# A change to a kernel

A Trainium2 kernel in raw Bass. Each change is traced through the code before it is run; then its result is given, and at the end why.

## The inputs

From the reference program:

~~~python
D_MODEL = 1024
BATCH = 1
SEQ = 256
DEPTH = 1
D_MIX = D_MODEL
ATTN_HEADS = 8
HEAD_DIM = 64
D_ATTN = ATTN_HEADS * HEAD_DIM
CONV_GROUPS = 8
D_CONV = D_MIX - D_ATTN
CONV_WIDTH = 3
IDX_HEADS = 8
IDX_DIM = 64
MAX_TOPK = 256
Q_BLOCK = 128
PEER_HEADS = 8
PEER_KEYS = 128
PEER_EXPERTS = PEER_KEYS * PEER_KEYS
PEER_HALF = 128
PEER_QDIM = 2 * PEER_HALF
PEER_TOPK = 16
EPS = 1e-6
SPLITS = [D_ATTN, D_ATTN, D_ATTN, D_CONV, D_CONV, D_CONV, IDX_HEADS * IDX_DIM, IDX_DIM, IDX_HEADS]
D_IN = sum(SPLITS)
DEPTH_2 = 2
N_Q_HEADS = 8
N_KV_HEADS = 2
ATTN_WIDTH = N_Q_HEADS * HEAD_DIM
KV_WIDTH = N_KV_HEADS * HEAD_DIM
WINDOW = 128
ATTN_BLOCK = 128
GMLP_GROUPS = 4
GMLP_GROUP_DIM = 128
GMLP_WIDTH = GMLP_GROUPS * GMLP_GROUP_DIM
CHUNK = 128
SPLITS_2 = (ATTN_WIDTH, KV_WIDTH, KV_WIDTH, ATTN_WIDTH,
          GMLP_WIDTH, GMLP_WIDTH, GMLP_WIDTH, D_MODEL, D_MODEL)
IN_WIDTH = sum(SPLITS_2)
ALPHA = (2 * DEPTH_2) ** 0.25
BETA = (8 * DEPTH_2) ** -0.25
LN_EPS = 1e-5
def setup_inputs(seed=0):
    out = dict(first_inputs(seed))
    for name, value in second_inputs(seed + 1).items():
        if name != "x":
            out[name + "_2"] = value
    return out
def setup_inputs(seed=0):
    import zlib
    import numpy as np
    out = dict(_drawn_inputs(seed))
    spreads = {}
    factors = {'norm2_w': 3.552,
     'q_norm_w': 8.0,
     'k_norm_w': 8.0,
     'conv_b': 8.0,
     'attn_out_norm_w': 4.049,
     'conv_out_norm_w': 4.512,
     'b_in_2': 8.0,
     'attn_sinks_2': 58.396,
     'gmlp_ln_g_2': 64.0,
     'gmlp_ln_b_2': 64.0,
     'b_spatial_2': 29.177,
     'b_out_2': 3.041}
    for name, (base, spread) in spreads.items():
        noise = np.random.default_rng([zlib.crc32(name.encode()), seed]).standard_normal(out[name].shape)
        drawn = base * np.exp(spread * noise) if base else spread * noise
        out[name] = __import__('jax').numpy.asarray(drawn.astype(out[name].dtype))
    for name, factor in factors.items():
        out[name] = (out[name] * factor).astype(out[name].dtype)
    return out
~~~

## The kernel

This version passes the check below. Parts that the changes do not touch are left out, as marked.

~~~python
from collections import namedtuple
from contextlib import ExitStack
import concourse.bass as bass
from concourse import mybir
ALU = mybir.AluOpType
ACT = mybir.ActivationFunctionType
AX = mybir.AxisListType.X
F32 = mybir.dt.float32
F32R = mybir.dt.float32r
I32 = mybir.dt.int32
U32 = mybir.dt.uint32
P = 128
T = 256
NT = T // P
D = 1024
KC = D // P
HEADS, DH = 8, 64
HC = HEADS * DH // P
TOPK = 64
IDX_SCALE = (64 ** -0.5) * (8 ** -0.5)
ATT_SCALE = DH ** -0.5
EXPERT_HEADS, KEYS, PICKS = 8, 128, 16
LAYERS = 2
ALPHA = (2 * LAYERS) ** 0.25
RMS_EPS, LN_EPS = 1e-6, 1e-5
LOW = -3.0e38
MASKED = -1.0e30
RING = 4
PRING = 4
WUNIT = KC * 256
WPIECE = KC * P
ADA_RING = 5
ADA_TILES = 6 * D // P
ROWS = 8
U_LEAD = 3
ROUTE_AT = 8
N1W, N2W, B_ADA, CONV_W, CONV_B, ATT_W, CNV_W, Q_W, K_W, COLS = 0, 8, 16, 64, 76, 80, 84, 88, 89, 90
BQ, BK, BUG, BZG, BZA, BGA, BGG, BOUT, LNG, LNB, LCOLS = 0, 4, 5, 9, 13, 17, 25, 33, 41, 49, 57
RV, RVG, RSP, LROWS = 0, 128, 640, 1152
def halves(name, n=512, chunks=KC, width=256):
    return [(name, at, min(width, n - at), chunks) for at in range(0, n, width)]
UNITS_1 = halves("iq") + [("idx", 0, 136, KC)]
# ... lines 43 to 45 left out
MIX_UNITS = len(UNITS_1)
def queries_of(h):
    return ("wq", h * 2 * KEYS, 2 * KEYS, KC)
def keys_of(h):
    return ("sub", h * 2 * KEYS, 4 * KEYS, 1)
PARKED = (2, 3, 4)
# ... lines 52 to 57 left out
def pieces(units):
    out, place = [], 0
    for n, (name, at, width, chunks) in enumerate(units):
        for j in range(width // P):
            out.append(Piece(n, j * P, chunks, place))
            place += 1
        place += name == "idx"
    return out, -(-place // PRING) * PRING
ADA_AFTER = {3: range(16, 21), 6: (21, 22), 7: (23, 24), 8: (25, 26), 9: (27, 28), 18: range(29, 34), 22: range(40, 48)}
ADA_AFTER_PARKED = range(34, 40)
PIECES_1, SPAN_1 = pieces(UNITS_1[:MIX_UNITS])
PIECES_2, SPAN_2 = pieces(UNITS_2)
LO_1 = "p" * 21 + "d" * 16
HI_2 = "paap" + "a" * 10 + "pa" * 4 + "a" * 40
LO_2 = "p" + "d" * 37 + "p" * 20 + "d" * 4
assert len(LO_1) == len(PIECES_1) and len(LO_2) == len(PIECES_2)
def starts(units):
    at = [0]
    for _, _, width, chunks in units:
        at.append(at[-1] + width * chunks)
    return at
AT_1, AT_2 = starts(ALL_UNITS_1), starts(UNITS_2)
SHARED = 6
EARLY_HEADS = 6
ROUTE_STEPS = 24
LAYER_STEPS = 32
assert N2 % RING == 0
def head1(h):
    return 2 * (h % 4) + h // 4
class Chain:
    def __init__(self, eng, sem, spare=None):
        self.eng, self.sem, self.base, self.n, self.spare = eng, sem, 0, 0, spare
    def mark(self, ins):
        self.n += 1
        ins.then_inc(self.sem, 1)
    def wait(self, back=0):
        self.eng.wait_ge(self.sem, self.base + self.n - back)
        if self.spare is not None:
            self.eng.sem_inc(self.spare)
    def link(self, ins):
        self.mark(ins)
        self.wait()
    def enter(self, i, per):
        self.start = self.base + self.n
        self.base, self.n, self.per = i * per + self.start, 0, per
    def leave(self, trips):
        assert self.n == self.per, (self.n, self.per)
        self.base, self.n, self.spare = self.start + trips * self.per, 0, None
def build(nc, a, out):
    ctx = ExitStack()
    with ctx:
        def sb(name, shape, dt=F32):
            return ctx.enter_context(nc.sbuf_tensor(name, shape, dt))
        def sem(name):
            return ctx.enter_context(nc.semaphore(name))
        wring = sb("wring", [P, RING, WUNIT])
        whi = sb("whi", [P, PRING, WPIECE], F32R)
        wlo = sb("wlo", [P, PRING, WPIECE], F32R)
        xh = sb("xh", [P, KC, T], F32R)
        xl = sb("xl", [P, KC, T], F32R)
        rows = sb("rows", [P, 2 * ROWS, D])
        xT = sb("xT", [P, KC, T])
        hT = sb("hT", [P, KC, T])
# ... lines 121 to 124 left out
        cols = sb("cols", [P, COLS])
        lcol = sb("lcol", [P, LAYERS, LCOLS])
        mod = sb("mod", [P, 48])
        gain = sb("gain", [P, KC])
        eps = sb("eps", [P, 2])
        ident = sb("ident", [P, P])
        ones = sb("ones", [P, P])
# ... lines 132 to 134 left out
        rstd = sb("rstd", [P, T])
# ... lines 136 to 145 left out
            def __init__(self, ap, at=0):
                self.ap, self.at = ap, at
            def take(self, n):
                self.at += n
                assert self.at <= self.ap.shape[1]
                return self.ap[:, self.at - n:self.at]
        r1 = Area(flat)
        ada = r1.take(ADA_RING * D).rearrange("p (s d) -> p s d", s=ADA_RING)
        cbc = r1.take(D)
# ... lines 155 to 160 left out
        w1 = Area(work[:, :])
# ... lines 162 to 225 left out
        def full(ap):
            return ap.bitcast(F32)
        pj = ctx.enter_context(nc.psum_tensor("pj", [P, 2, 512], F32))
        aux = ctx.enter_context(nc.psum_tensor("aux", [P, 6, 512], F32))
        h2_tok = [pj[:, :, :].rearrange("p b n -> p (b n)"), aux[:, 0:2, :].rearrange("p b n -> p (b n)")]
        x_loaded, c_loaded, cols_loaded, par_loaded = sem("x_loaded"), sem("c_loaded"), sem("cols_loaded"), sem("par_loaded")
        w_loaded = [sem(f"w_loaded{s}") for s in range(RING)]
        parked_loaded = [sem(f"parked_loaded{k}") for k in range(len(PARKED))]
        ada_loaded = [sem(f"ada_loaded{s}") for s in range(ADA_RING)]
        ada_used = sem("ada_used")
        pool_chain, dve_chain, act_chain = sem("pool_chain"), sem("dve_chain"), sem("act_chain")
        pool_spare, dve_spare, sp_spare = sem("pool_spare"), sem("dve_spare"), sem("sp_spare")
        const_ready = sem("const_ready")
        c_silu = sem("c_silu")
        squares = sem("squares")
        sums = sem("sums")
        std_ready = sem("std_ready")
        h_ready = sem("h_ready")
        h_scaled = sem("h_scaled")
        proj = sem("proj")
        w_hi = {"a": sem("w_hi_act"), "p": sem("w_hi_pool")}
        w_lo = {"d": sem("w_lo_dve"), "p": sem("w_lo_pool")}
        h_split, mix_hi, mix_split = sem("h_split"), sem("mix_hi"), sem("mix_split")
        xh_ready, x_split = sem("xh_ready"), sem("x_split")
        y_hi, y_split, merged_hi, merged_split = sem("y_hi"), sem("y_split"), sem("merged_hi"), sem("merged_split")
        taken_act, taken_dve = sem("taken_act"), sem("taken_dve")
# ... lines 252 to 256 left out
        def at(l, per, k):
            return k if l is None else l * per + k
# ... lines 259 to 285 left out
        def seats(banks):
            out, m = [], 0
            for b, n in enumerate(banks):
                out += [(b, j, m, m + n) for j in range(n)]
                m += n
            return out
        SEATS_1, SEATS_2 = seats(BANKS_1), seats(BANKS_2)
        assert len(SEATS_1) == M1 and len(SEATS_2) == M2
        def chunk_out(m, l=None, width=T):
            b, j, _, _ = (SEATS_1 if l is None else SEATS_2)[m]
            return pj[:, b % 2, j * T:j * T + width]
        def chunk_wait(eng, m, l=None):
            if l is None:
                eng.wait_ge(proj, SEATS_1[m][3])
            else:
                eng.wait_ge(proj, l * M2 + (M1 + SEATS_2[m][3]))
        def done(units, token_major):
            n, out = 0, []
            for name, at, width, _ in units:
                for j in range(width // P):
                    if name not in token_major:
                        n += 1
                        out.append(n)
                    else:
                        n += NT if at and j == 0 else 0
                        out.append(n if at else n + 1)
                n += name == "idx"
            return out
# ... lines 314 to 318 left out
        def bank_free(pe, m, l=None):
            own, at_ = (OWN_1, SEATS_1) if l is None else (OWN_2, SEATS_2)
            b, j, first, _ = at_[m]
            if j == 0 and b >= 2:
                last = at_[first - 1][2]
                who = own[last - 1]
                n = own[:last].count(who)
                taken_ = {"a": taken_act, "d": taken_dve}[who]
                if l is None:
                    pe.wait_ge(taken_, n)
                else:
                    pe.wait_ge(taken_, l * {"a": A2, "d": D2}[who] + {"a": A1, "d": D1}[who] + n)
        def w_wait(eng, n, l=None):
            if l is None:
                eng.wait_ge(w_loaded[n % RING], 16 * (n // RING + 1))
            else:
                eng.wait_ge(w_loaded[(N1 + n) % RING], l * (16 * N2 // RING) + 16 * ((N1 + n) // RING + 1))
        def w_slot(n, l=None):
            _, _, width, chunks = (UNITS_1 if l is None else UNITS_2)[n]
            s = n % RING if l is None else (N1 + n) % RING
            return wring[:, s, 0:chunks * width].rearrange("p (k n) -> p k n", n=width)
        def parts(n, l=None):
            piece = (PIECES_1 if l is None else PIECES_2)[n]
            return [z[:, piece.place % PRING, 0:piece.chunks * P].rearrange("p (k n) -> p k n", n=P) for z in (whi, wlo)]
        def part_pairs(n):
            def at_(k, l):
                s = (PIECES_1 if l is None else PIECES_2)[n].place % PRING
                return [z[:, s:s + 2, k * P:(k + 1) * P] for z in (whi, wlo)]
            return at_
        def piece_of_unit(n, l=None):
            piece = (PIECES_1 if l is None else PIECES_2)[n]
            return w_slot(piece.unit, l)[:, :, piece.column:piece.column + P]
        def split_hi(eng, n, l=None):
            plan, span = (PIECES_1, 0) if l is None else (PIECES_2, SPAN_2)
            if plan[n].column == 0 or (l is not None and HI_2[n - 1] != HI_2[n]):
                w_wait(eng, plan[n].unit, l)
            before = [k for k, z in enumerate(plan) if z.place <= plan[n].place - PRING]
            if before:
                if l is None:
                    eng.wait_ge(proj, DONE_1[before[-1]])
                else:
                    eng.wait_ge(proj, l * M2 + (M1 + DONE_2[before[-1]]))
            elif l is not None:
                last = [k for k, z in enumerate(plan) if z.place <= plan[n].place - PRING + span][-1]
                eng.wait_ge(proj, l * M2 + (M1 + DONE_2[last] - M2))
            if l is None or HI_2[n] == "a":
                nc.scalar.copy(parts(n, l)[0], piece_of_unit(n, l)).then_inc(w_hi["a"], 1)
            else:
                eng.sem_inc(pool_spare)
                eng.tensor_copy(parts(n, l)[0], piece_of_unit(n, l)).then_inc(w_hi["p"], 1)
        def split_lo(eng, who, n, l=None):
            assert (LO_1 if l is None else LO_2)[n] == who
            if l is None:
                eng.wait_ge(w_hi["a"], n + 1)
            else:
                by = HI_2[n]
                eng.wait_ge(w_hi[by], l * HI_2.count(by) + ((len(LO_1) if by == "a" else 0) + HI_2[:n + 1].count(by)))
            hi, lo = parts(n, l)
            eng.tensor_tensor(lo, piece_of_unit(n, l), full(hi), ALU.subtract).then_inc(w_lo[who], 1)
        def split_wait(eng, n, l=None):
            if l is None:
                eng.wait_ge(w_lo[LO_1[n]], LO_1[:n + 1].count(LO_1[n]))
            else:
                who = LO_2[n]
                eng.wait_ge(w_lo[who], l * LO_2.count(who) + (LO_1.count(who) + LO_2[:n + 1].count(who)))
        def last_piece(u, plan):
            return max(n for n, z in enumerate(plan) if z.unit == u)
        def q1(h, t):
            return qn[64 * (h // 4):64 * (h // 4) + 64, h % 4, t * P:(t + 1) * P]
        def k1(h, s):
            return kn[64 * (h // 4):64 * (h // 4) + 64, h % 4, 0:s]
        def q2(h, t):
            return qT[64 * (h // 4):64 * (h // 4) + 64, h % 4, t * P:(t + 1) * P]
        def k2(h, s):
            return kT[64 * (h // 4):64 * (h // 4) + 64, 0:s]
        def probs(buf, t, h):
            s = (t + 1) * P
            return buf[t][:, h * s:(h + 1) * s]
        def probs_T(buf, t, s):
            return buf[t][:, s * HEADS * P:(s + 1) * HEADS * P].rearrange("p (h q) -> p h q", q=P)
        def logit_bank(t, h):
            return aux[:, h // 4, (h % 4) * P:(h % 4 + 1) * P] if t == 0 else \
                aux[:, 2 + h // 2, (h % 2) * T:(h % 2 + 1) * T]
        block = ctx.enter_context(nc.Block())
        @block.sync
        def _(sp):
            sp.dma_start(xT[:, :, :], a["xT"].rearrange("c p t -> p c t")).then_inc(x_loaded, 16)
            def load_ada(n):
                if n >= ADA_RING:
                    sp.wait_ge(ada_used, n - ADA_RING + 1)
                sp.dma_start(ada[:, n % ADA_RING, :], a["w_ada"][n]).then_inc(ada_loaded[n % ADA_RING], 16)
            for n in range(2 * KC):
                load_ada(n)
            for n, (name, at, width, chunks) in enumerate(UNITS_1):
                if n >= RING:
                    was = n - RING
                    if was < MIX_UNITS:
                        split_wait(sp, last_piece(was, PIECES_1))
                        if UNITS_1[was][0] == "idx":
                            sp.wait_ge(proj, DONE_1[last_piece(was, PIECES_1)] + 1)
                    elif UNITS_1[was][0] == "wq":
                        sp.wait_ge(queries, UNITS_1[was][1] // P + 2)
                    else:
                        sp.wait_ge(expert_scores, UNITS_1[was][1] // (2 * KEYS) + 2)
                sp.dma_start(wring[:, n % RING, 0:width * chunks], a["w1"][:, AT_1[n]:AT_1[n + 1]]).then_inc(w_loaded[n % RING], 16)
                for k in ADA_AFTER.get(n, ()):
                    load_ada(k)
                if n == MIX_UNITS - 1:
                    sp.wait_ge(mix_split, NT + HC)
                    for k in range(len(PARKED)):
                        sp.dma_start(parked[k], a["w1"][:, AT_1[N1 + k]:AT_1[N1 + k + 1]]).then_inc(parked_loaded[k], 16)
                    for k in ADA_AFTER_PARKED:
                        load_ada(k)
            sp.wait_ge(queries, 2 * EXPERT_HEADS)
            sp.wait_ge(expert_scores, EXPERT_HEADS)
            with sp.Fori(0, LAYERS) as l:
                for n, (name, at, width, chunks) in enumerate(UNITS_2):
                    slot = (N1 + n) % RING
                    if n == 1:
                        sp.wait_ge(v_loaded[ROWS - 1], 16 * NT * EXPERT_HEADS * PICKS // ROWS)
                        sp.sem_inc(sp_spare)
                    if n >= RING:
                        last = last_piece(n - RING, PIECES_2)
                        if last and PIECES_2[last - 1].unit == n - RING and LO_2[last - 1] != LO_2[last]:
                            split_wait(sp, last - 1, l)
                            sp.sem_inc(sp_spare)
                        split_wait(sp, last, l)
                    else:
                        k = last_piece(n - RING + N2, PIECES_2)
                        who = LO_2[k]
                        sp.wait_ge(w_lo[who], l * LO_2.count(who) + (LO_1.count(who) - LO_2[k + 1:].count(who)))
                    sp.dma_start(wring[:, slot, 0:width * chunks],
                                 a["w2"][bass.ds(l, 1), :, AT_2[n]:AT_2[n + 1]].rearrange("o p n -> (o p) n")).then_inc(w_loaded[slot], 16)
            sp.wait_ge(x_ready, KC * (1 + LAYERS))
            sp.dma_start(out.rearrange("c p t -> p c t"), xT[:, :, :]).then_inc(stored, 16)
            sp.wait_ge(stored, 16)
        @block.gpsimd
        def _(pool):
            chain = Chain(pool, pool_chain)
            spare = pool_spare
            pool.memset(eps[:, 0:1], RMS_EPS).then_inc(const_ready, 1)
            pool.memset(eps[:, 1:2], LN_EPS).then_inc(const_ready, 1)
            pool.memset(ones[:, :], 1.0).then_inc(const_ready, 1)
            pool.memset(zeros[:, 0:1], 0.0).then_inc(u_used, ROWS)
            pool.memset(zeros[:, 1:], 0.0).then_inc(v_used, ROWS)
            pool.memset(mean[:, :], 1.0 / D).then_inc(const_ready, 1)
            chain.link(pool.memset(ident[:, :], 0.0))
            pool.affine_select(out=ident[:, :], in_=ident[:, :], compare_op=ALU.not_equal, fill=1.0, base=0,
                               pattern=[[-1, P]], channel_multiplier=1).then_inc(const_ready, 1)
            chain.link(pool.memset(blk[:, :], 1.0))
            pool.affine_select(out=blk[:, 0:DH], in_=blk[:, 0:DH], compare_op=ALU.is_ge, fill=0.0, base=DH - 1,
                               pattern=[[0, DH]], channel_multiplier=-1).then_inc(const_ready, 1)
            pool.affine_select(out=blk[:, DH:], in_=blk[:, DH:], compare_op=ALU.is_ge, fill=0.0, base=-DH,
                               pattern=[[0, DH]], channel_multiplier=1).then_inc(const_ready, 1)
            pool.iota(count16[:, :], pattern=[[1, PICKS]], base=0, channel_multiplier=0).then_inc(const_ready, 1)
            pool.memset(u[:, :, 0:2], 0.0).then_inc(const_ready, 1)
            for n in range(10):
                split_lo(pool, "p", n)
            for t in range(NT):
                pool.wait_ge(idx_score, t + 1)
                pool.affine_select(out=score[t], in_=score[t], compare_op=ALU.is_ge, fill=LOW, base=t * P,
                                   pattern=[[-1, (t + 1) * P]], channel_multiplier=1).then_inc(idx_causal, 1)
                split_lo(pool, "p", 10 + t)
            for n in range(12, LO_1.count("p")):
                split_lo(pool, "p", n)
            pool.wait_ge(par_loaded, 48)
            pool.affine_select(out=wsT[:, :, :], in_=wsT[:, :, :], compare_op=ALU.is_ge, fill=0.0, base=0,
                               pattern=[[0, LAYERS * 4], [1, P]], channel_multiplier=-1).then_inc(const_ready, 1)
            base = 4 + 2 + 4 + 4 + NT
            for c in range(HC):
                pool.wait_ge(taken_act, base + 4 + c + 1)
                pool.tensor_tensor(u[:, c, 2:], u[:, c, 2:], cc[:, c, :], ALU.mult).then_inc(u_ready, 1)
            def gather(which, par, i, j):
                table, at, loaded, used = (a["peer_u"], 0, u_loaded, u_used) if which == "u" else (a["peer_v"], ROWS, v_loaded, v_used)
                if which == "v" and j < 2 * len(PARKED):
                    pool.wait_ge(queries, 2 * PARKED[j // 2] + 2)
                pool.wait_ge(used, i * (2 * PICKS) + (par * PICKS + j + 1))
                pool.sem_inc(spare)
                pool.indirect_dma_start(
                    out=rows[:, at + j % ROWS, :], out_offset=None, in_=table,
                    in_offset=bass.IndirectOffsetOnAxis(ap=expert[par % 2][:, j:j + 1], axis=0)) \
                    .then_inc(loaded[j % ROWS], 16)
            def picked_rows(par, i, more=True):
                for j in range(ROWS):
                    gather("v", par, i, j)
                if more:
                    pool.wait_ge(routed, 2 * i + (par + 2))
                    pool.sem_inc(spare)
                for k in range(PICKS):
                    if more:
                        gather("u", par + 1, i, k)
                    if 0 <= k - U_LEAD + 1 < PICKS - ROWS:
                        gather("v", par, i, ROWS + k - U_LEAD + 1)
# ... lines 512 to 542 left out
        def _(act):
            chain = Chain(act, act_chain)
            act.dma_start(cbc, a["c"].partition_broadcast(P).rearrange("p o d -> p (o d)")).then_inc(c_loaded, 16)
            act.dma_start(cols[:, :], a["cols"]).then_inc(cols_loaded, 16)
            act.wait_ge(c_loaded, 16)
            nc.scalar.activation(cbc, cbc, ACT.Silu).then_inc(c_silu, 1)
            act.wait_ge(x_loaded, 16)
            for c in range(KC):
                nc.scalar.activation(sq[:, c, :], xT[:, c, :], ACT.Square).then_inc(squares, 1)
            act.wait_ge(const_ready, 2)
            act.wait_ge(sums, 1)
            nc.scalar.activation(rstd[:, :], aux[:, 0, 0:T], ACT.Sqrt, bias=eps[:, 0:1], scale=1.0 / D).then_inc(std_ready, 1)
            rounded = [0]
            def round_to(n, l=None):
                for k in range(rounded[0], n):
                    if l is None or HI_2[k] == "a":
                        split_hi(act, k, l)
                rounded[0] = n
            round_to(2)
            for c in range(KC):
                act.wait_ge(h_scaled, c + 1)
                nc.scalar.activation(xh[:, c, :], hT[:, c, :], ACT.Identity, bias=mod[:, c:c + 1])
                nc.scalar.activation(hT[:, c, :], hT[:, c, :], ACT.Identity, bias=mod[:, c:c + 1]).then_inc(h_ready, 1)
            round_to(PRING)
            act.dma_start(wsT[:, :, :], a["wsT"].rearrange("g s t -> s g t")).then_inc(par_loaded, 16)
            act.dma_start(sink[:, :, :].rearrange("p l h -> p (l h)"),
                          a["sink"].partition_broadcast(P).rearrange("p o d -> p (o d)")).then_inc(par_loaded, 16)
            act.dma_start(lcol[:, :, :], a["lcol"]).then_inc(par_loaded, 16)
            taken = [0]
            def take(dst, func=ACT.Copy, l=None, width=T, sq_to=None, **kw):
                m = taken[0]
                taken[0] += 1
                chunk_wait(act, m, l)
                if sq_to is not None:
                    nc.scalar.activation(sq_to, chunk_out(m, l, width), ACT.Square).then_inc(qk_sq, 1)
                nc.scalar.activation(dst, chunk_out(m, l, width), func, **kw).then_inc(taken_act, 1)
            for c in range(4):
                take(iqT[:, c, :])
# ... lines 581 to 597 left out
            def qk_root(n):
                for b in range(2):
                    act.wait_ge(qk_sum, 2 * n + b + 1)
                    nc.scalar.activation(sq[:, 4 * n + 2 * b:4 * n + 2 * b + 2, :].rearrange("p c t -> p (c t)"),
                                         aux[:, 2 * n + b, :], ACT.Sqrt, bias=eps[:, 0:1], scale=1.0 / DH).then_inc(qk_std, 1)
            qk_root(0)
            for t in range(NT):
# ... lines 605 to 611 left out
            def exps(s, buf, t, l=None):
                act.wait_ge(s["negmax"], at(l, NT, t + 1))
                for h in range(HEADS):
                    nc.scalar.activation(probs(buf, t, h), probs(buf, t, h), ACT.Exp, bias=smax[:, t, h:h + 1],
                                         accum_out=ssum[:, t, h:h + 1]).then_inc(s["probs"], 1)
            def p_out(s, buf, t, l=None):
                for k in range(t + 1):
                    for hh in range(2):
                        b = 2 * t + 2 * k + hh
                        act.wait_ge(s["p_turned"], at(l, 6, b + 1))
                        nc.scalar.copy(probs_T(buf, t, k)[:, 4 * hh:4 * hh + 4, :].rearrange("p h q -> p (h q)"), aux[:, b, :]) \
                            .then_inc(s["p_out"], 1)
# ... lines 624 to 642 left out
            act.wait_ge(conv_sum, 1)
            nc.scalar.activation(rstd[:, :], aux[:, 4, 0:T], ACT.Sqrt, bias=eps[:, 0:1], scale=1.0 / 512).then_inc(conv_std, 1)
            for t in range(NT):
                ts = slice(t * P, (t + 1) * P)
                act.wait_ge(att1["y_turned"], t + 1)
                for c in range(HC):
                    nc.scalar.activation(yaT[:, c, ts], aux[:, 2 + t, c * P:(c + 1) * P], ACT.Copy,
                                         scale=cols[:, ATT_W + c:ATT_W + c + 1]).then_inc(att1["y_done"], 1)
                act.wait_ge(att1["y_done"], (t + 1) * HC)
                nc.scalar.copy(xh[:, 0:HC, ts], yaT[:, :, ts]).then_inc(mix_hi, 1)
            for c in range(HC):
                act.wait_ge(conv_done, c + 1)
                nc.scalar.copy(xh[:, HC + c, :], cc[:, c, :]).then_inc(mix_hi, 1)
            for c in range(KC):
                act.wait_ge(taken_dve, c + 1)
                nc.scalar.activation(sq[:, c, :], xT[:, c, :], ACT.Square).then_inc(squares, 1)
                if c in (1, 3):
                    round_to(c + 34)
            act.wait_ge(sums, 2)
            nc.scalar.activation(rstd[:, :], aux[:, 5, 0:T], ACT.Sqrt, bias=eps[:, 0:1], scale=1.0 / D).then_inc(std_ready, 1)
            for c in range(KC):
                act.wait_ge(h_scaled, KC + c + 1)
                nc.scalar.activation(hT[:, c, :], hT[:, c, :], ACT.Identity, bias=mod[:, 3 * KC + c:3 * KC + c + 1]).then_inc(h_ready, 1)
            def next_head(g):
                nc.scalar.copy(s_cur[:, :, :].rearrange("p s k -> p (s k)"),
                               s_all[:, bass.ds(g, 1), :].rearrange("p o k -> p (o k)")).then_inc(s_taken, 1)
            def scored(lo, hi):
                for h in range(lo, hi):
                    for s in range(2):
                        act.wait_ge(queries, 2 * h + s + 1)
                        if h >= 2:
                            act.wait_ge(expert_scores, h - 1)
                        nc.scalar.copy(pq[:, h % 2, s, :], aux[:, 4 + s, 0:T]).then_inc(queries_out, 1)
                    act.wait_ge(expert_scores, h + 1)
                    nc.scalar.copy(s_all[:, h::EXPERT_HEADS, :], aux[:, h % 2, :].rearrange("p (n k) -> p n k", n=NT)).then_inc(scores_out, 1)
            def gate_exps(t, par, i, first=False, last=False):
                g = t * EXPERT_HEADS + par
                if first:
                    act.wait_ge(routed, 1)
                else:
                    act.wait_ge(diag_ready, 2 * i + g)
                nc.scalar.activation(gate, top, ACT.Exp, bias=negtop, accum_out=gate_sum).then_inc(gate_exp, 1)
                if not last:
                    next_head(2 * i + (g + 1))
            def gelus(t, par, i):
                g = t * EXPERT_HEADS + par
                act.wait_ge(u_used, i * (2 * PICKS) + ((g + 1) * PICKS + ROWS))
                nc.scalar.activation(act_dots, dots, ACT.Gelu_apprx_tanh).then_inc(dots_act, 1)
# ... lines 691 to 722 left out
            def input_hi(l):
                for c in range(KC):
                    act.wait_ge(x_ready, l * KC + (c + 1))
                    nc.scalar.copy(xh[:, c, :], xT[:, c, :]).then_inc(xh_ready, 1)
            input_hi(0)
            with act.Fori(0, LAYERS) as l:
                taken[0] = 0
                def col(n):
                    return lcol[:, bass.ds(l, 1), n:n + 1].rearrange("p o n -> p (o n)")
# ... lines 732 to 763 left out
                for t in range(NT):
                    act.wait_ge(vn_stat, l * NT + (t + 1))
                    nc.scalar.activation(mv[:, t, 1:2], mv[:, t, 1:2], ACT.Sqrt, bias=eps[:, 1:2]).then_inc(vn_std, 1)
                for c in range(KC):
                    take(sga[:, c, :], ACT.Sigmoid, l, bias=col(BGA + c))
# ... lines 769 to 776 left out
                for c in range(HC):
                    nc.scalar.copy(xh[:, c, :], ya2T[:, c, :]).then_inc(y_hi, 1)
                for c in range(KC - 2, KC):
                    take(sgg[:, c, :], ACT.Sigmoid, l, bias=col(BGG + c))
# ... lines 781 to 808 left out
        def _(pe):
# ... lines 810 to 812 left out
            def next_pieces(n, l=None):
                first = piece[0]
                piece[0] += n
                for k in range(first, first + n):
                    split_wait(pe, k, l)
                return first
            def by_parts(o, w, x, start=True, stop=True):
                mm(o, w[0], x[0], start=start, stop=False)
                mm(o, w[0], x[1], start=False, stop=False)
                return mm(o, w[1], x[0], start=False, stop=stop)
            def input_parts(ready, count, at=0):
                seen = set()
                def chunk_parts(k):
                    if k not in seen:
                        pe.wait_ge(ready, count(k))
                        seen.add(k)
                    return xh[:, at + k, :], xl[:, at + k, :]
                return chunk_parts
            def whole(x, n, l=None):
                for _ in range(n):
                    hi, lo = parts(next_pieces(1, l), l)
                    chunks = hi.shape[1]
                    m = chunk[0]
                    chunk[0] += 1
                    bank_free(pe, m, l)
                    for k in range(chunks):
                        ins = by_parts(chunk_out(m, l), (hi[:, k, :], lo[:, k, :]), x(k), k == 0, k == chunks - 1)
                    ins.then_inc(proj, 1)
# ... lines 841 to 883 left out
            def qk_sums(n):
                pe.wait_ge(qk_sq, 4 * n + 4)
                pe.wait_ge(idx_relu, 2 + 2 * n)
                for b in range(2):
                    mm(aux[:, 2 * n + b, :], blk[:, :], sq[:, 4 * n + 2 * b:4 * n + 2 * b + 2, :].rearrange("p c t -> p (c t)"),
                       start=True, stop=True).then_inc(qk_sum, 1)
# ... lines 890 to 893 left out
            def logits(s, q, k, l=None):
                for t in range(NT):
                    for h in range(HEADS):
                        ins = mm(logit_bank(t, h), q(h, t), k(h, (t + 1) * P), start=True, stop=True)
                        if h % (4 >> t) == (4 >> t) - 1:
                            ins.then_inc(s["logits"], 1)
            def turn_p(s, buf, l=None):
                for t in range(NT):
                    pe.wait_ge(s["probs"], at(l, NT * HEADS, (t + 1) * HEADS))
                    for k in range(t + 1):
                        for h in range(HEADS):
                            b = 2 * t + 2 * k + h // 4
                            ins = nc.tensor.transpose(aux[:, b, (h % 4) * P:(h % 4 + 1) * P], probs(buf, t, h)[:, k * P:(k + 1) * P], ident[:, :])
                            if h % 4 == 3:
                                ins.then_inc(s["p_turned"], 1)
            def sum_v(s, buf, v, l=None):
                for t in range(NT):
                    pe.wait_ge(s["p_out"], at(l, 6, 2 if t == 0 else 6))
                    for h in range(HEADS):
                        for k in range(t + 1):
                            ins = mm(aux[:, t, h * DH:(h + 1) * DH], probs_T(buf, t, k)[:, h, :], v(h, k), start=(k == 0), stop=(k == t))
                    ins.then_inc(s["summed"], 1)
            def turn_y(s, y, l=None):
                for t in range(NT):
                    pe.wait_ge(s["y_ready"], at(l, NT, t + 1))
                    for c in range(HC):
                        ins = nc.tensor.transpose(aux[:, 2 + t, c * P:(c + 1) * P], y[:, t, c * P:(c + 1) * P], ident[:, :])
                    ins.then_inc(s["y_turned"], 1)
# ... lines 922 to 938 left out
            ins.then_inc(sums, 1)
            pe.wait_ge(h_ready, 2 * KC)
            def turn_h2(t):
                for c in range(KC):
                    ins = nc.tensor.transpose(h2_tok[t][:, c * P:(c + 1) * P], hT[:, c, t * P:(t + 1) * P], ident[:, :])
                ins.then_inc(h2_turned, 1)
# ... lines 945 to 972 left out
            def zero_sums(t):
                for b in range(2):
                    mm(aux[:, 2 + 2 * t + b, :], zeros[:, :], hT[:, 0:2, :].rearrange("p c t -> p (c t)"),
                       start=True, stop=False, skip_group_check=True)
            def sum_rows(t, par, i, picks=PICKS):
                g = t * EXPERT_HEADS + par
                pe.wait_ge(diag_ready, 2 * i + (g + 1))
                for j in range(picks):
                    pe.wait_ge(v_loaded[j % ROWS], i * 64 + 16 * (2 * g + j // ROWS + 1))
                    for b in range(2):
                        ins = mm(aux[:, 2 + 2 * t + b, :], diag[:, j, :], rows[:, ROWS + j % ROWS, b * 512:(b + 1) * 512],
                                 start=False, stop=False, skip_group_check=True)
                    ins.then_inc(v_used, 1)
            def turn_sums(t):
                for b in range(2):
                    pe.wait_ge(peer_out, 2 * t + b + 1)
                    for c in range(4):
                        ins = nc.tensor.transpose(h2_tok[t][:, (4 * b + c) * P:(4 * b + c + 1) * P],
                                                  peer_tok[:, (4 * b + c) * P:(4 * b + c + 1) * P], ident[:, :])
                    ins.then_inc(peer_turned, 1)
# ... lines 993 to 1013 left out
            with pe.Fori(0, LAYERS) as l:
                chunk[0], piece[0] = 0, 0
                pe.wait_ge(const_ready, 10)
                def bias_row(n, width):
                    return brow[:, bass.ds(l, 1), n:n + width].rearrange("o l n -> o (l n)")
                x = input_parts(x_split, lambda k: l * KC + (k + 1))
# ... lines 1020 to 1064 left out
        @block.vector
        def _(dve):
            v = nc.vector
            spare = dve_spare
            chain = Chain(dve, dve_chain)
            def ada_dots(lo, hi):
                for n in range(lo, hi):
                    dve.wait_ge(ada_loaded[n % ADA_RING], 16 * (n // ADA_RING + 1))
                    tile = ada[:, n % ADA_RING, :]
                    v.tensor_tensor_reduce(tile, tile, cbc, 1.0, 0.0, ALU.mult, ALU.add, mod[:, n:n + 1]).then_inc(ada_used, 1)
            def ada_bias(lo, hi):
                dve.wait_ge(ada_used, hi)
                chain.link(v.tensor_tensor(mod[:, lo:hi], mod[:, lo:hi], cols[:, B_ADA + lo:B_ADA + hi], ALU.add))
            def ada_tiles(lo, hi):
                ada_dots(lo, hi)
                ada_bias(lo, hi)
            def part(n):
                return mod[:, n * KC:(n + 1) * KC]
            def norm(n, weight, scale):
                chain.link(v.tensor_scalar(gain[:, :], part(scale), 1.0, None, ALU.add))
                chain.link(v.tensor_tensor(gain[:, :], gain[:, :], cols[:, weight:weight + KC], ALU.mult))
                dve.wait_ge(std_ready, n + 1)
                chain.link(v.reciprocal(rstd[:, :], rstd[:, :]))
                for c in range(KC):
                    v.scalar_tensor_tensor(hT[:, c, :], xT[:, c, :], gain[:, c:c + 1], rstd[:, :], ALU.mult, ALU.mult).then_inc(h_scaled, 1)
            dve.wait_ge(c_silu, 1)
            dve.wait_ge(cols_loaded, 16)
            ada_tiles(0, 2 * KC)
            dve.wait_ge(x_loaded, 16)
            norm(0, N1W, 1)
            for c in range(KC):
                dve.wait_ge(h_ready, c + 1)
                v.tensor_tensor(xl[:, c, :], hT[:, c, :], full(xh[:, c, :]), ALU.subtract).then_inc(h_split, 1)
            ada_tiles(2 * KC, 3 * KC)
            dve.wait_ge(taken_act, 6)
            for h in range(HEADS):
                for t in range(NT):
                    dve.wait_ge(idx_relu, 2 * t + h // (4 >> t) + 1)
                    w, r = iw[:, t, head1(h):head1(h) + 1], probs(relu, t, h)
                    if h == 0:
                        chain.mark(v.tensor_scalar(score[t], r, w, None, ALU.mult))
                    else:
                        chain.wait(back=1)
# ... lines 1108 to 1126 left out
            for n, (z, w) in enumerate(((qn, Q_W), (kn, K_W))):
# ... lines 1128 to 1130 left out
                chain.link(v.reciprocal(r, r))
                v.scalar_tensor_tensor(z, z, cols[:, w:w + 1], r, ALU.mult, ALU.mult).then_inc(qk_ready, 1)
            def mask_logits(s, buf, bias, t, l=None):
                for h in range(HEADS):
                    dve.wait_ge(s["logits"], at(l, 6, 2 * t + h // (4 >> t) + 1))
                    if l is not None:
                        dve.sem_inc(spare)
                    chain.mark(v.tensor_tensor_reduce(probs(buf, t, h), logit_bank(t, h), bias(t, h), ATT_SCALE, LOW,
                                                      ALU.add, ALU.max, smax[:, t, h:h + 1]))
                chain.wait()
            lowered = [LO_1.count("p")]
            def low_to(n, l=None):
                for k in range(lowered[0], n):
                    split_lo(dve, "d", k, l)
                lowered[0] = n
            low_to(25)
            ada_dots(3 * KC, 3 * KC + ADA_RING)
            dve.wait_ge(keep_ready, 2)
            for t in range(NT):
                mask_logits(att1, p_buf, lambda t, h: keep[t], t)
                v.tensor_scalar(smax[:, t, :], smax[:, t, :], -1.0, None, ALU.mult).then_inc(att1["negmax"], 1)
                low_to(27 + 2 * t)
            def over_sums(s, y, t, l=None):
                chain.link(v.reciprocal(ssum[:, t, :], ssum[:, t, :]))
                dve.wait_ge(s["summed"], at(l, NT, t + 1))
                return v.tensor_tensor(y[:, t, :].rearrange("p (h d) -> p h d", d=DH),
                                       aux[:, t, :].rearrange("p (h d) -> p h d", d=DH),
                                       ssum[:, t, :].unsqueeze(2).broadcast_to([P, HEADS, DH]), ALU.mult)
# ... lines 1159 to 1189 left out
            for t in range(NT):
                ts = slice(t * P, (t + 1) * P)
                dve.wait_ge(mix_hi, t + 1)
                v.tensor_tensor(xl[:, 0:HC, ts], yaT[:, :, ts], full(xh[:, 0:HC, ts]), ALU.subtract).then_inc(mix_split, 1)
            for c in range(HC):
                dve.wait_ge(mix_hi, NT + c + 1)
                v.tensor_tensor(xl[:, HC + c, :], cc[:, c, :], full(xh[:, HC + c, :]), ALU.subtract).then_inc(mix_split, 1)
            late = 4 * KC
            ada_dots(3 * KC + ADA_RING, late)
# ... lines 1199 to 1210 left out
            def flat2(ap):
                return ap.rearrange("p s k -> p (s k)")
# ... lines 1213 to 1226 left out
            def route(i, g):
# ... lines 1228 to 1242 left out
                if g:
                    dve.wait_ge(v_used, i * (2 * PICKS) + ((g - 1) * PICKS + ROWS))
                v.scalar_tensor_tensor(expert[g % 2], picked[:, 0, :], float(KEYS), picked[:, 1, :], ALU.mult, ALU.add).then_inc(routed, 1)
            def picked_head(t, par, i, more=True):
                g = t * EXPERT_HEADS + par
                for j in range(PICKS):
# ... lines 1249 to 1251 left out
                    row = rows[:, j % ROWS, :]
                    v.tensor_tensor_reduce(row, row, h2_tok[t], 1.0, 0.0, ALU.mult, ALU.add, dots[:, j:j + 1]).then_inc(u_used, 1)
                dve.wait_ge(gate_exp, 2 * i + (g + 1))
                chain.link(v.reciprocal(gate_inv, gate_sum))
# ... lines 1256 to 1272 left out
            def join(t, b):
                dve.wait_ge(peer_turned, 2 * t + b + 1)
                for c in range(4 * b, 4 * b + 4):
                    x = xT[:, c, t * P:(t + 1) * P]
                    ins = v.scalar_tensor_tensor(x, h2_tok[t][:, c * P:(c + 1) * P], mod[:, 5 * KC + c:5 * KC + c + 1], x, ALU.mult, ALU.add)
                    if t:
                        ins.then_inc(x_ready, 1)
# ... lines 1280 to 1292 left out
            for b in range(2):
                half = slice(b * 512, (b + 1) * 512)
                v.tensor_tensor(peer_tok[:, half], aux[:, 4 + b, :], row[:, half], ALU.add).then_inc(peer_out, 1)
            for b in range(2):
                join(1, b)
            with dve.Fori(0, LAYERS) as l:
                chain.enter(l, LAYER_STEPS)
                chain.spare = spare
                def taken(n):
                    dve.wait_ge(taken_act, l * A2 + (A1 + n))
                def col(n):
                    return lcol[:, bass.ds(l, 1), n:n + 1].rearrange("p o n -> p (o n)")
                lowered[0] = 1
                def merged_low(c):
                    dve.wait_ge(merged_hi, l * KC + (c + 1))
                    v.tensor_tensor(xl[:, c, :], sga[:, c, :], full(xh[:, c, :]), ALU.subtract).then_inc(merged_split, 1)
                low_to(1, l)
                for c in range(KC):
                    dve.wait_ge(xh_ready, l * KC + (c + 1))
                    v.tensor_tensor(xl[:, c, :], xT[:, c, :], full(xh[:, c, :]), ALU.subtract).then_inc(x_split, 1)
                low_to(12, l)
                for t in range(NT):
# ... lines 1315 to 1319 left out
                for t in range(NT):
# ... lines 1321 to 1324 left out
                    dve.wait_ge(att2["negmax"], l * NT + (t + 1))
                    v.tensor_tensor(ssink[:, t, :], smax[:, t, :], sk, ALU.add).then_inc(att2["sink_in"], 1)
                    low_to(16 + 2 * t, l)
                low_to(26, l)
# ... lines 1329 to 1355 left out
                for c in range(2 * HC):
                    dve.wait_ge(y_hi, l * 2 * HC + (c + 1))
                    v.tensor_tensor(xl[:, c, :], (ya2T if c < HC else ug)[:, c % HC, :], full(xh[:, c, :]), ALU.subtract).then_inc(y_split, 1)
                taken(A2)
                for c in range(2 * KC):
# ... lines 1361 to 1387 left out
def kernel(**inputs):
# ... lines 1389 to 1392 left out
    def units(plan, w):
        out = []
        for name, at, width, chunks in plan:
            z = w[name][:, at:at + width]
            out.append(z.reshape(chunks, P, width).transpose(1, 0, 2).reshape(P, chunks * width))
        return np.concatenate(out, 1)
    def col(z):
        return z.reshape(-1, P).T
# ... lines 1401 to 1407 left out
    def cut(z, n, width):
        return z[..., at2[n]:at2[n] + width]
# ... lines 1410 to 1435 left out
    for name, z in arrays.items():
        arrays[name] = z = np.ascontiguousarray(z)
        aps[name] = nc.dram_tensor("in_" + name, z.shape, mybir.dt.from_np(z.dtype), kind="ExternalInput").ap()
    out = nc.dram_tensor("out_T", (KC, P, T), F32, kind="ExternalOutput").ap()
# ... lines 1440 to 1443 left out
~~~

## The check

Each version is built for the chip and then run in the instruction-level simulator with its race detector on. The run must end, and the outputs must be finite and agree with the reference within bounds. A version can fail by a data race, a semaphore race, a deadlock, NaN or inf, wrong values, a read of memory that it has not written, or a refusal by the build. The simulator fills memory that was never written with NaN and refuses most reads of bytes that still belong to an earlier tile.

## Change 1, to the kernel above

~~~diff
--- before.py
+++ after.py
@@ -30,6 +30,7 @@
 WUNIT = KC * 256
 WPIECE = KC * P
 ADA_RING = 5
+UNIT_0_AFTER = 12
 ADA_TILES = 6 * D // P
 ROWS = 8
 U_LEAD = 3
@@ -67,10 +68,12 @@
 ADA_AFTER_PARKED = range(34, 40)
 PIECES_1, SPAN_1 = pieces(UNITS_1[:MIX_UNITS])
 PIECES_2, SPAN_2 = pieces(UNITS_2)
-LO_1 = "p" * 21 + "d" * 16
+LO_1 = "d" * 4 + "p" * 17 + "d" * 16
 HI_2 = "paap" + "a" * 10 + "pa" * 4 + "a" * 40
 LO_2 = "p" + "d" * 37 + "p" * 20 + "d" * 4
 assert len(LO_1) == len(PIECES_1) and len(LO_2) == len(PIECES_2)
+def ada_column(n):
+    return n if n >= 2 * KC else n // 2 + (KC if n % 2 == 0 else 0)
 def starts(units):
     at = [0]
     for _, _, width, chunks in units:
@@ -239,6 +242,7 @@
         c_silu = sem("c_silu")
         squares = sem("squares")
         sums = sem("sums")
+        h_weighted, rstd_ready, mod_ready = sem("h_weighted"), sem("rstd_ready"), sem("mod_ready")
         std_ready = sem("std_ready")
         h_ready = sem("h_ready")
         h_scaled = sem("h_scaled")
@@ -406,9 +410,13 @@
             def load_ada(n):
                 if n >= ADA_RING:
                     sp.wait_ge(ada_used, n - ADA_RING + 1)
-                sp.dma_start(ada[:, n % ADA_RING, :], a["w_ada"][n]).then_inc(ada_loaded[n % ADA_RING], 16)
+                sp.dma_start(ada[:, n % ADA_RING, :], a["w_ada"][ada_column(n)]).then_inc(ada_loaded[n % ADA_RING], 16)
+            def load_unit(n):
+                sp.dma_start(wring[:, n % RING, 0:AT_1[n + 1] - AT_1[n]], a["w1"][:, AT_1[n]:AT_1[n + 1]]).then_inc(w_loaded[n % RING], 16)
             for n in range(2 * KC):
                 load_ada(n)
+                if n == UNIT_0_AFTER - 1:
+                    load_unit(0)
             for n, (name, at, width, chunks) in enumerate(UNITS_1):
                 if n >= RING:
                     was = n - RING
@@ -420,7 +428,8 @@
                         sp.wait_ge(queries, UNITS_1[was][1] // P + 2)
                     else:
                         sp.wait_ge(expert_scores, UNITS_1[was][1] // (2 * KEYS) + 2)
-                sp.dma_start(wring[:, n % RING, 0:width * chunks], a["w1"][:, AT_1[n]:AT_1[n + 1]]).then_inc(w_loaded[n % RING], 16)
+                if n:
+                    load_unit(n)
                 for k in ADA_AFTER.get(n, ()):
                     load_ada(k)
                 if n == MIX_UNITS - 1:
@@ -472,14 +481,18 @@
                                pattern=[[0, DH]], channel_multiplier=1).then_inc(const_ready, 1)
             pool.iota(count16[:, :], pattern=[[1, PICKS]], base=0, channel_multiplier=0).then_inc(const_ready, 1)
             pool.memset(u[:, :, 0:2], 0.0).then_inc(const_ready, 1)
-            for n in range(10):
+            pool.wait_ge(rstd_ready, 1)
+            for c in range(KC):
+                pool.wait_ge(h_weighted, c + 1)
+                pool.tensor_tensor(hT[:, c, :], hT[:, c, :], rstd[:, :], ALU.mult).then_inc(h_scaled, 1)
+            for n in range(4, 10):
                 split_lo(pool, "p", n)
             for t in range(NT):
                 pool.wait_ge(idx_score, t + 1)
                 pool.affine_select(out=score[t], in_=score[t], compare_op=ALU.is_ge, fill=LOW, base=t * P,
                                    pattern=[[-1, (t + 1) * P]], channel_multiplier=1).then_inc(idx_causal, 1)
                 split_lo(pool, "p", 10 + t)
-            for n in range(12, LO_1.count("p")):
+            for n in range(12, LO_1.rindex("p") + 1):
                 split_lo(pool, "p", n)
             pool.wait_ge(par_loaded, 48)
             pool.affine_select(out=wsT[:, :, :], in_=wsT[:, :, :], compare_op=ALU.is_ge, fill=0.0, base=0,
@@ -549,6 +562,9 @@
             act.wait_ge(x_loaded, 16)
             for c in range(KC):
                 nc.scalar.activation(sq[:, c, :], xT[:, c, :], ACT.Square).then_inc(squares, 1)
+            act.wait_ge(cols_loaded, 16)
+            for c in range(KC):
+                nc.scalar.activation(hT[:, c, :], xT[:, c, :], ACT.Copy, scale=cols[:, N1W + c:N1W + c + 1]).then_inc(h_weighted, 1)
             act.wait_ge(const_ready, 2)
             act.wait_ge(sums, 1)
             nc.scalar.activation(rstd[:, :], aux[:, 0, 0:T], ACT.Sqrt, bias=eps[:, 0:1], scale=1.0 / D).then_inc(std_ready, 1)
@@ -558,11 +574,14 @@
                     if l is None or HI_2[k] == "a":
                         split_hi(act, k, l)
                 rounded[0] = n
-            round_to(2)
             for c in range(KC):
+                if 2 * c == UNIT_0_AFTER:
+                    round_to(2)
                 act.wait_ge(h_scaled, c + 1)
-                nc.scalar.activation(xh[:, c, :], hT[:, c, :], ACT.Identity, bias=mod[:, c:c + 1])
-                nc.scalar.activation(hT[:, c, :], hT[:, c, :], ACT.Identity, bias=mod[:, c:c + 1]).then_inc(h_ready, 1)
+                act.wait_ge(mod_ready, 2 * c + 2)
+                for h in (xh, hT):
+                    ins = nc.scalar.activation(h[:, c, :], hT[:, c, :], ACT.Identity, bias=mod[:, c:c + 1], scale=gain[:, c:c + 1])
+                ins.then_inc(h_ready, 1)
             round_to(PRING)
             act.dma_start(wsT[:, :, :], a["wsT"].rearrange("g s t -> s g t")).then_inc(par_loaded, 16)
             act.dma_start(sink[:, :, :].rearrange("p l h -> p (l h)"),
@@ -1071,7 +1090,8 @@
                 for n in range(lo, hi):
                     dve.wait_ge(ada_loaded[n % ADA_RING], 16 * (n // ADA_RING + 1))
                     tile = ada[:, n % ADA_RING, :]
-                    v.tensor_tensor_reduce(tile, tile, cbc, 1.0, 0.0, ALU.mult, ALU.add, mod[:, n:n + 1]).then_inc(ada_used, 1)
+                    v.tensor_tensor_reduce(tile, tile, cbc, 1.0, 0.0, ALU.mult, ALU.add,
+                                           mod[:, ada_column(n):ada_column(n) + 1]).then_inc(ada_used, 1)
             def ada_bias(lo, hi):
                 dve.wait_ge(ada_used, hi)
                 chain.link(v.tensor_tensor(mod[:, lo:hi], mod[:, lo:hi], cols[:, B_ADA + lo:B_ADA + hi], ALU.add))
@@ -1089,12 +1109,30 @@
                     v.scalar_tensor_tensor(hT[:, c, :], xT[:, c, :], gain[:, c:c + 1], rstd[:, :], ALU.mult, ALU.mult).then_inc(h_scaled, 1)
             dve.wait_ge(c_silu, 1)
             dve.wait_ge(cols_loaded, 16)
-            ada_tiles(0, 2 * KC)
-            dve.wait_ge(x_loaded, 16)
-            norm(0, N1W, 1)
-            for c in range(KC):
+            lowered = [0]
+            def low_to(n, l=None):
+                for k in range(lowered[0], n):
+                    split_lo(dve, "d", k, l)
+                lowered[0] = n
+            def h_low(c):
                 dve.wait_ge(h_ready, c + 1)
                 v.tensor_tensor(xl[:, c, :], hT[:, c, :], full(xh[:, c, :]), ALU.subtract).then_inc(h_split, 1)
+            dve.wait_ge(const_ready, 3)
+            for c in range(KC):
+                ada_dots(2 * c, 2 * c + 2)
+                if c == 2:
+                    dve.wait_ge(std_ready, 1)
+                    v.reciprocal(rstd[:, :], rstd[:, :]).then_inc(rstd_ready, 1)
+                dve.wait_ge(ada_used, 2 * c + 2)
+                v.tensor_scalar(gain[:, c:c + 1], mod[:, KC + c:KC + c + 1], cols[:, B_ADA + KC + c:B_ADA + KC + c + 1], ones[:, 0:1],
+                                ALU.add, ALU.add).then_inc(mod_ready, 1)
+                v.tensor_tensor(mod[:, c:c + 1], mod[:, c:c + 1], cols[:, B_ADA + c:B_ADA + c + 1], ALU.add).then_inc(mod_ready, 1)
+                for k in {3: (0, 1), 4: (2, 3), 5: (4,), 6: (5,), 7: (6,)}.get(c, ()):
+                    h_low(k)
+                if 2 * c == UNIT_0_AFTER:
+                    low_to(1)
+            h_low(KC - 1)
+            low_to(4)
             ada_tiles(2 * KC, 3 * KC)
             dve.wait_ge(taken_act, 6)
             for h in range(HEADS):
@@ -1138,11 +1176,7 @@
                     chain.mark(v.tensor_tensor_reduce(probs(buf, t, h), logit_bank(t, h), bias(t, h), ATT_SCALE, LOW,
                                                       ALU.add, ALU.max, smax[:, t, h:h + 1]))
                 chain.wait()
-            lowered = [LO_1.count("p")]
-            def low_to(n, l=None):
-                for k in range(lowered[0], n):
-                    split_lo(dve, "d", k, l)
-                lowered[0] = n
+            lowered[0] = LO_1.rindex("p") + 1
             low_to(25)
             ada_dots(3 * KC, 3 * KC + ADA_RING)
             dve.wait_ge(keep_ready, 2)
~~~

### Trace

1. The diff, in order.
 - Constants: `UNIT_0_AFTER = 12`. `LO_1` becomes 4 d, 17 p, 16 d. `ada_column(n)` permutes the first 16 ada tiles.
 - Semaphores: `h_weighted`, `rstd_ready`, `mod_ready` are new.
 - SP: the ada source is permuted, and weight unit 0 is loaded after ada tile 11.
 - Pool: new product `hT *= rstd` that increments `h_scaled`. Its low splits start at piece 4 and end at `rindex("p")`.
 - ACT: writes `hT = xT * n1w`, moves `round_to(2)` to c = 6, and applies scale `gain` and bias `mod`.
 - DVE: `ada_tiles(0, 16)` and `norm(0, ...)` are replaced by a per-chunk loop over `mod`, `gain`, `rstd`, `xl` and `wlo`. `low_to` moves up, and `lowered` is reset later.

2. Index permutation. n = 0 gives 0 + 8 = 8, n = 1 gives 0, n = 2 gives 9, n = 14 gives 15, n = 15 gives 7. All 16 columns are covered once, and n = 16 maps to 16. SP reads `a["w_ada"][ada_column(n)]`, and DVE writes `mod[:, ada_column(n):...]` from slot `n % 5`. Both use one map, so tile and column agree. The slot waits still count n: `ada_used` n - 4 for load n.

3. Arithmetic. Old: (x · (1 + scale) · n1w · rstd) + shift. New: ACT stores x · n1w, Pool multiplies by rstd, and ACT computes `scale * in + bias` with `gain[c]` = (mod[8+c] + b_ada[8+c]) + 1 and bias `mod[c]` + b_ada[c]. The value is equal up to rounding. `mod[:, 8:16]` no longer receives its bias in place. Does a printed line read it later? The later printed readers use 0..7, 16..23 (in `ada_bias`), 3·KC and 5·KC; `part(1)` was read only by `norm(0, N1W, 1)`. No reader of the unbiased columns is printed.

4. DVE read after write. Trip c: `ada_dots(2c, 2c+2)`, then `dve.wait_ge(ada_used, 2 * c + 2)` before either instruction reads `mod`. For c = 0 the wait is 2, for c = 7 it is 16. The Trainium skill, on the Vector engine, warns that consecutive ops do not make a same-engine read after write safe; this wait supplies the needed semaphore. `tensor_scalar` writes `gain[c]` and the next op touches only `mod[c]`, so that pair has no dependency. The scalar `ones[:, 0:1]` is the third Pool increment of `const_ready`, matched by `dve.wait_ge(const_ready, 3)`. The two pointer scalars are both fp32, and all are full-partition SBUF operands.

5. rstd and hT. ACT writes `rstd` and increments `std_ready`. At c = 2 DVE waits for 1, takes the reciprocal and increments `rstd_ready`. Pool waits for that and for `h_weighted` c + 1, then multiplies in place. ACT waits for `h_scaled` c + 1. So hT[c] goes ACT, Pool, ACT, DVE with a semaphore at every crossing. Pool's operands are SBUF fp32, legal there. ACT's first read of `cols` follows `act.wait_ge(cols_loaded, 16)`. Later ACT rewrites of `rstd` follow its own `h_scaled` 8 wait, hence Pool's last read.

6. ACT pair. `xh` is written first without an increment, then hT in place with `h_ready`. Both read the same hT[c]; the second overwrites it. The second's input and output coincide element for element. DVE's `h_low(c)` waits on the second, which completes after the first: the Trainium skill gives the ScalarE queue as strict FIFO. `mod_ready` 2c + 2 covers both `gain[c]` and `mod[c]`: 2 at c = 0, 16 at c = 7.

7. Can `h_scaled` be met by two engines? Pool gives 1..8. DVE gives 9..16 in the second norm. DVE reaches that only after `h_low(7)`, which waits `h_ready` 8, which follows ACT's wait for `h_scaled` 8. Pool's increments are therefore all before DVE's, and no early wait can be met by DVE. The second norm's write of `gain` is likewise after ACT's last read of it, through the same `h_ready` 8.

8. Removed `dve.wait_ge(x_loaded, 16)`. DVE later updates `xT`. ACT waited `x_loaded` before producing `std_ready`, and DVE waits `std_ready`, so the load is still ordered before it. ACT's new reads of `xT` precede `h_weighted`, then Pool's `h_scaled`, then `h_ready` 8, before any DVE write of `xT`.

9. Does the interleaving deadlock? Loads 0..4 need nothing; load 5 needs `ada_used` 1. DVE at c = 2 has needed loads 0..5 and waits `std_ready`. ACT's path there is squares, 8 copies, `const_ready` 2, `sums` 1; none needs Pool past its constants or DVE past `c_silu`. Part of PE's sum code is left out; the printed waits do not turn back.
 - c = 3 does `h_low(0)`, `h_low(1)`: ACT needs `mod_ready` 4, given at c = 1.
 - c = 4 needs `mod_ready` 8, given at c = 3; c = 5 needs 10, given at c = 4; c = 6 does `h_low(5)` and needs 12, given at c = 5.
 - ACT at c = 6 runs `round_to(2)` first. It waits unit 0, loaded after load 11, which needs `ada_used` 7, reached at c = 3. DVE `low_to(1)` then needs `w_hi` a 1, produced there without any wait on `mod_ready` 14.
 - c = 7 does `h_low(6)`, which needs 14, given at c = 6. Then `h_low(7)` needs 16, already given.
 - `low_to(4)` needs `w_hi` 4. ACT's `round_to(PRING)` waits for unit 1, issued after load 15, which needs `ada_used` 11.
 No cycle.

10. Split counts. Pieces 0..3 belong to units 0 and 1, and piece 4 is `idx`, so no unit is split between engines at the new boundary. SP at unit 4 waits piece 1: `w_lo` d 2. At unit 5 it waits piece 3: d 4. At unit 6 it waits piece 4: p 1. Pool makes 4..9, 10, 11, 12..20, with `rindex` giving 20: 17 increments, equal to the count of p. DVE resumes at 21, the same start as before, so piece 21 is d 5 and its `split_wait` counts 5. Layer waits use `LO_1.count(who)`, which moves with the string: 17 and 20.

11. After the loop DVE waits on ada 16..23. Loads 16..20 follow unit 3, which has no reuse wait. Loads 21, 22 follow unit 6, which needs piece 4 by Pool and the projection of `idx`. Pool reaches piece 4 once its eight products finish; PE needs pieces 0..3, finished by `low_to(4)` before `ada_tiles(16, 24)`. Had the low splits stood after that call, this would close a cycle; they stand before it.

12. Unit 0's early load: `load_unit(0)` is issued once and `if n:` skips it in the loop, so `w_loaded[0]` is 16 for unit 0. Its size is `AT_1[1] - AT_1[0]`, width times chunks. The slot is in `wring`, its own tensor, with no earlier user. Closed.

13. Chain counts: four `dve_chain` marks vanish before the loops. `Chain.enter` takes `start` from the running count, and `per` concerns only loop bodies, so `LAYER_STEPS` holds. Loop bodies were not edited. `aux[:, 0, ...]` is read by ACT before `std_ready`; the projection input reaches PE through `h_split`, which descends from it, so later bank reuse stays ordered.

14. Weighing. No fault is found. The riskiest access is the in-place hT chain across ACT, Pool and ACT with `gain` as scale. It is closed by `act.wait_ge(h_scaled, c + 1)` with `act.wait_ge(mod_ready, 2 * c + 2)`. The second risk, the reuse of `h_scaled` by two engines, is closed by `h_low(KC - 1)`. The forecast is a pass, the residual doubt resting on the left-out lines.

Verdict before the run: it passes the check (chance of passing: 88 in 100).

### Result

The version passed the check.

## Why change 1 passed

A near version failed with a data race:

~~~text
RaceCondition: Single-core race (core 0)
READ(ones) without proper synchronization with prior op WRITE(ones) which is Pool instruction #7, but this READ is only synchronized with Pool instructions through #4.
Prior Instruction I-483 :  PL Memset out=[dt.float32@ones_set:[[128, 128], [1, 128]]] mode=Const constant=1065353216  update:S[const_ready]++1
[cut]
~~~

From that version to this one:

~~~diff
--- before.py
+++ after.py
@@ -1118,4 +1118,5 @@
                 dve.wait_ge(h_ready, c + 1)
                 v.tensor_tensor(xl[:, c, :], hT[:, c, :], full(xh[:, c, :]), ALU.subtract).then_inc(h_split, 1)
+            dve.wait_ge(const_ready, 3)
             for c in range(KC):
                 ada_dots(2 * c, 2 * c + 2)
@@ -1127,6 +1128,6 @@
                                 ALU.add, ALU.add).then_inc(mod_ready, 1)
                 v.tensor_tensor(mod[:, c:c + 1], mod[:, c:c + 1], cols[:, B_ADA + c:B_ADA + c + 1], ALU.add).then_inc(mod_ready, 1)
-                if c:
-                    h_low(c - 1)
+                for k in {3: (0, 1), 4: (2, 3), 5: (4,), 6: (5,), 7: (6,)}.get(c, ()):
+                    h_low(k)
                 if 2 * c == UNIT_0_AFTER:
                     low_to(1)
~~~

The easiest break is the new operand `ones[:, 0:1]` in the DVE `tensor_scalar` that makes `gain`. Pool writes `ones` by memset, and that memset is the third increment of `const_ready`, after the two on `eps`. The line `dve.wait_ge(const_ready, 3)` before the loop covers it, and the rule comes from the code and the message: a cross-engine read must follow a wait that includes the writer.

The near version lacked that wait. Its message names WRITE(ones), Pool instruction #7, a memset of 1.0 that updates `const_ready`, and a READ known to follow Pool only through #4. The reader is not named, but the added wait is DVE's, and this `tensor_scalar` is the only printed DVE read of `ones`. In that version its first run, at c = 0, came before DVE's wait for `std_ready` at c = 2, and no printed DVE wait ahead of it follows Pool's memsets. The moved `h_low` calls differ too, but they touch `hT`, `xh` and `xl`, not `ones`, so they do not bear on this message. By the code they remove a second fault: the near version called `h_low(0)` at c = 1, which waits for `h_ready` 1, while that needs the `rstd_ready` that DVE gives only at c = 2.

The other crossings of `hT`, `rstd`, `gain` and `mod` in the new lines hold by `h_weighted`, `std_ready`, `rstd_ready`, `h_scaled` with `mod_ready`, and `h_ready`. `dve.wait_ge(ada_used, 2 * c + 2)` guards the same-engine read of `mod`; a semaphore is one of the cures that the Trainium skill's Vector engine page names.

The trace in hindsight. The forecast was right. Step 4 decided it: it counted `ones` as the third increment and matched it to `dve.wait_ge(const_ready, 3)`, exactly the wait the near version lacked. Step 14 ranked the `hT` chain and `h_scaled` as riskiest instead. Step 11 is incomplete: `ada_tiles(16, 24)` also needs tile 23, loaded after unit 7, which waits for unit 3's last low piece, done by Pool. Step 9 rested on left-out PE sum code and step 3 on left-out readers of `mod`; the pass settles both for the simulator. A chip run is not run.

To carry over. When a change gives an engine a new constant operand written by another engine, count the writer's place among the shared semaphore's increments and find a wait of at least that count, or another wait that includes the writer, before the first read.
